# Padding of on-chip buffers in the set-up, retention and attention phases

A Trainium2 kernel in raw Bass, reviewed for correctness before it was run.

## The reference

~~~python
import jax, jax.numpy as jnp
from jax import lax
import numpy as np
D_MODEL = 1024
BATCH = 1
SEQ = 2048
DEPTH = 1
DEC_BATCH = 1
DEC_SEQ = 512
PAST_LEN = 128
MIX_WIDTH = D_MODEL
RET_WIDTH = MIX_WIDTH // 2
RET_HEADS = 4
RET_DK = RET_WIDTH // RET_HEADS
RET_DV = RET_WIDTH // RET_HEADS
RET_CHUNK = 128
MLA_HEADS = 8
MLA_D_NOPE = 64
MLA_D_ROPE = 32
MLA_D_V = (MIX_WIDTH - RET_WIDTH) // MLA_HEADS
MLA_Q_LORA = D_MODEL // 4
MLA_KV_LORA = D_MODEL // 8
MLA_BLOCK_Q = 128
N_EXPERTS = 16
EXPERT_FF = D_MODEL
EC_CAPACITY_FACTOR = 2
ROPE_BASE = 10000.0
LN_EPS = 1e-5
RMS_EPS = 1e-6
DN_ALPHA = (2.0 * DEPTH) ** 0.25
DN_BETA = (8.0 * DEPTH) ** -0.25
IN_COLS = 4 * RET_WIDTH + MLA_Q_LORA + MLA_KV_LORA + MLA_D_ROPE
kernel_name = "hymba_retnet_mla_ec_moe_encoder"
def layer_norm(x, w, b):
    xf = x.astype(jnp.float32)
    mu = jnp.mean(xf, axis=-1, keepdims=True)
    var = jnp.mean(jnp.square(xf - mu), axis=-1, keepdims=True)
    return ((xf - mu) * lax.rsqrt(var + LN_EPS) * w.astype(jnp.float32) + b.astype(jnp.float32)).astype(x.dtype)
def rms_norm(x, w):
    xf = x.astype(jnp.float32)
    ms = jnp.mean(jnp.square(xf), axis=-1, keepdims=True)
    return (xf * lax.rsqrt(ms + RMS_EPS) * w.astype(jnp.float32)).astype(x.dtype)
def rope(x):
    S, d = x.shape[1], x.shape[-1]
    inv = 1.0 / (ROPE_BASE ** (jnp.arange(0, d, 2, dtype=jnp.float32) / d))
    ang = jnp.arange(S, dtype=jnp.float32)[:, None] * inv[None, :]
    shape = (S,) + (1,) * (x.ndim - 3) + (d // 2,)
    cos = jnp.cos(ang).reshape(shape)
    sin = jnp.sin(ang).reshape(shape)
    xf = x.astype(jnp.float32)
    x1, x2 = xf[..., : d // 2], xf[..., d // 2:]
    return jnp.concatenate([x1 * cos - x2 * sin, x2 * cos + x1 * sin], axis=-1).astype(x.dtype)
def retention_one_direction(q, k, v, log_gamma, strict):
    B, H, S, dk = q.shape
    dv = v.shape[-1]
    C = RET_CHUNK
    n = S // C
    qc = q.reshape(B, H, n, C, dk)
    kc = k.reshape(B, H, n, C, dk)
    vc = v.reshape(B, H, n, C, dv)
    pos = jnp.arange(C, dtype=jnp.float32)
    diff = pos[:, None] - pos[None, :]
    mask = (diff > 0) if strict else (diff >= 0)
    decay = jnp.where(mask[None], jnp.exp(log_gamma[:, None, None] * jnp.maximum(diff, 0.0)[None]), 0.0)
    scores = jnp.einsum('bhncd,bhnmd->bhncm', qc, kc) * decay[None, :, None]
    o_intra = jnp.einsum('bhncm,bhnme->bhnce', scores, vc)
    k_w = jnp.exp(log_gamma[:, None] * (C - 1 - pos)[None, :])
    kv = jnp.einsum('bhncd,bhnce->nbhde', kc * k_w[None, :, None, :, None], vc)
    chunk_decay = jnp.exp(log_gamma * C)[None, :, None, None]
    def step(state, kv_c):
        return chunk_decay * state + kv_c, state
    _, prev = lax.scan(step, jnp.zeros((B, H, dk, dv), q.dtype), kv)
    q_w = jnp.exp(log_gamma[:, None] * (pos + 1.0)[None, :])
    o_cross = jnp.einsum('bhncd,nbhde->bhnce', qc * q_w[None, :, None, :, None], prev)
    return (o_intra + o_cross).reshape(B, H, S, dv)
def bidirectional_retention(q, k, v, log_gamma_fwd, log_gamma_bwd):
    fwd = retention_one_direction(q, k, v, log_gamma_fwd, False)
    flip = lambda t: jnp.flip(t, axis=2)
    bwd = flip(retention_one_direction(flip(q), flip(k), flip(v), log_gamma_bwd, True))
    return fwd + bwd
def mla_attention(q_nope, q_rope, k_nope, k_rope, v):
    B, S, H, _ = q_nope.shape
    nb = S // MLA_BLOCK_Q
    scale = (MLA_D_NOPE + MLA_D_ROPE) ** -0.5
    def to_blocks(t):
        return jnp.moveaxis(t.reshape((B, nb, MLA_BLOCK_Q) + t.shape[2:]), 1, 0)
    def block(args):
        qn, qr = args
        s = (jnp.einsum('bqhd,bkhd->bhqk', qn, k_nope)
             + jnp.einsum('bqhd,bkd->bhqk', qr, k_rope)).astype(jnp.float32) * scale
        p = jax.nn.softmax(s, axis=-1).astype(v.dtype)
        return jnp.einsum('bhqk,bkhd->bqhd', p, v)
    out = lax.map(block, (to_blocks(q_nope), to_blocks(q_rope)))
    return jnp.moveaxis(out, 0, 1).reshape(B, S, H * MLA_D_V)
def token_mixer(x, w_in, ret_decay_fwd, ret_decay_bwd, ret_gn_w, mla_q_norm_w, mla_w_uq,
                mla_kv_norm_w, mla_w_ukv, mla_out_norm_w, w_out):
    B, S, _ = x.shape
    proj = x @ w_in
    sizes = [RET_WIDTH, RET_WIDTH, RET_WIDTH, RET_WIDTH, MLA_Q_LORA, MLA_KV_LORA, MLA_D_ROPE]
    offsets = np.cumsum(sizes)[:-1].tolist()
    rq, rk, rv, rg, cq, ckv, kr = jnp.split(proj, offsets, axis=-1)
    rq = rope(rq.reshape(B, S, RET_HEADS, RET_DK))
    rk = rope(rk.reshape(B, S, RET_HEADS, RET_DK)) * (RET_DK ** -0.5)
    rv = rv.reshape(B, S, RET_HEADS, RET_DV)
    to_bhsd = lambda t: jnp.transpose(t, (0, 2, 1, 3)).astype(jnp.float32)
    o = bidirectional_retention(to_bhsd(rq), to_bhsd(rk), to_bhsd(rv),
                                jax.nn.log_sigmoid(ret_decay_fwd.astype(jnp.float32)),
                                jax.nn.log_sigmoid(ret_decay_bwd.astype(jnp.float32)))
    o = jnp.transpose(o, (0, 2, 1, 3))
    mu = jnp.mean(o, axis=-1, keepdims=True)
    var = jnp.mean(jnp.square(o - mu), axis=-1, keepdims=True)
    o = ((o - mu) * lax.rsqrt(var + LN_EPS)).reshape(B, S, RET_WIDTH) * ret_gn_w.astype(jnp.float32)
    ret_out = jax.nn.silu(rg) * o.astype(x.dtype)
    q = (rms_norm(cq, mla_q_norm_w) @ mla_w_uq).reshape(B, S, MLA_HEADS, MLA_D_NOPE + MLA_D_ROPE)
    q_nope, q_rope = q[..., :MLA_D_NOPE], rope(q[..., MLA_D_NOPE:])
    kv = (rms_norm(ckv, mla_kv_norm_w) @ mla_w_ukv).reshape(B, S, MLA_HEADS, MLA_D_NOPE + MLA_D_V)
    k_nope, v = kv[..., :MLA_D_NOPE], kv[..., MLA_D_NOPE:]
    k_rope = rope(kr)
    mla_out = rms_norm(mla_attention(q_nope, q_rope, k_nope, k_rope, v), mla_out_norm_w)
    return jnp.concatenate([ret_out, mla_out], axis=-1) @ w_out
def expert_choice_moe(x2d, w_router, w_gate, w_up, w_down):
    n, D = x2d.shape
    cap = EC_CAPACITY_FACTOR * n // N_EXPERTS
    affinity = jax.nn.softmax((x2d @ w_router).astype(jnp.float32), axis=-1)
    gates, idx = lax.top_k(affinity.T, cap)
    xe = x2d[idx]
    h = jax.nn.silu(jnp.einsum('ecd,edf->ecf', xe, w_gate)) * jnp.einsum('ecd,edf->ecf', xe, w_up)
    ye = jnp.einsum('ecf,efd->ecd', h, w_down) * gates[..., None].astype(x2d.dtype)
    return jnp.zeros_like(x2d).at[idx.reshape(-1)].add(ye.reshape(-1, D))
def encoder_layer(x, w_in, ret_decay_fwd, ret_decay_bwd, ret_gn_w, mla_q_norm_w, mla_w_uq,
                  mla_kv_norm_w, mla_w_ukv, mla_out_norm_w, w_out, ln1_w, ln1_b,
                  w_router, w_gate, w_up, w_down, ln2_w, ln2_b):
    mix = token_mixer(x, w_in, ret_decay_fwd, ret_decay_bwd, ret_gn_w, mla_q_norm_w, mla_w_uq,
                      mla_kv_norm_w, mla_w_ukv, mla_out_norm_w, w_out)
    x = layer_norm(DN_ALPHA * x + mix, ln1_w, ln1_b)
    B, S, D = x.shape
    moe = expert_choice_moe(x.reshape(B * S, D), w_router, w_gate, w_up, w_down).reshape(B, S, D)
    return layer_norm(DN_ALPHA * x + moe, ln2_w, ln2_b)
def setup_inputs(seed: int = 0) -> dict:
    key = jax.random.key(seed)
    ks = jax.random.split(key, 24)
    f32 = jnp.float32
    nrm = lambda k, shape, scale: jax.random.normal(k, shape, f32) * scale
    decay_base = jnp.asarray(np.log(2.0 ** (5 + np.arange(RET_HEADS)) - 1.0), f32)
    return {
        "x_prompt": nrm(ks[0], (BATCH, SEQ, D_MODEL), 1.0),
        "x_sample": nrm(ks[1], (DEC_BATCH, DEC_SEQ, D_MODEL), 1.0),
        "w_in": nrm(ks[2], (DEPTH, D_MODEL, IN_COLS), D_MODEL ** -0.5),
        "ret_decay_fwd": decay_base[None] + nrm(ks[3], (DEPTH, RET_HEADS), 0.1),
        "ret_decay_bwd": decay_base[None] + nrm(ks[4], (DEPTH, RET_HEADS), 0.1),
        "ret_gn_w": 1.0 + nrm(ks[5], (DEPTH, RET_WIDTH), 0.01),
        "mla_q_norm_w": 1.0 + nrm(ks[6], (DEPTH, MLA_Q_LORA), 0.01),
        "mla_w_uq": nrm(ks[7], (DEPTH, MLA_Q_LORA, MLA_HEADS * (MLA_D_NOPE + MLA_D_ROPE)), MLA_Q_LORA ** -0.5),
        "mla_kv_norm_w": 1.0 + nrm(ks[8], (DEPTH, MLA_KV_LORA), 0.01),
        "mla_w_ukv": nrm(ks[9], (DEPTH, MLA_KV_LORA, MLA_HEADS * (MLA_D_NOPE + MLA_D_V)), MLA_KV_LORA ** -0.5),
        "mla_out_norm_w": 1.0 + nrm(ks[10], (DEPTH, MLA_HEADS * MLA_D_V), 0.01),
        "w_out": nrm(ks[11], (DEPTH, MIX_WIDTH, D_MODEL), MIX_WIDTH ** -0.5 * DN_BETA),
        "ln1_w": 1.0 + nrm(ks[12], (DEPTH, D_MODEL), 0.01),
        "ln1_b": nrm(ks[13], (DEPTH, D_MODEL), 0.01),
        "w_router": nrm(ks[14], (DEPTH, D_MODEL, N_EXPERTS), D_MODEL ** -0.5),
        "w_gate": nrm(ks[15], (DEPTH, N_EXPERTS, D_MODEL, EXPERT_FF), D_MODEL ** -0.5),
        "w_up": nrm(ks[16], (DEPTH, N_EXPERTS, D_MODEL, EXPERT_FF), D_MODEL ** -0.5),
        "w_down": nrm(ks[17], (DEPTH, N_EXPERTS, EXPERT_FF, D_MODEL), EXPERT_FF ** -0.5 * DN_BETA),
        "ln2_w": 1.0 + nrm(ks[18], (DEPTH, D_MODEL), 0.01),
        "ln2_b": nrm(ks[19], (DEPTH, D_MODEL), 0.01),
    }
def reference(x_prompt, x_sample, w_in, ret_decay_fwd, ret_decay_bwd, ret_gn_w, mla_q_norm_w, mla_w_uq,
              mla_kv_norm_w, mla_w_ukv, mla_out_norm_w, w_out, ln1_w, ln1_b, w_router, w_gate, w_up,
              w_down, ln2_w, ln2_b):
    y_prompt = x_prompt
    y_sample = x_sample
    for l in range(DEPTH):
        layer_params = (w_in[l], ret_decay_fwd[l], ret_decay_bwd[l], ret_gn_w[l], mla_q_norm_w[l], mla_w_uq[l],
                        mla_kv_norm_w[l], mla_w_ukv[l], mla_out_norm_w[l], w_out[l], ln1_w[l], ln1_b[l],
                        w_router[l], w_gate[l], w_up[l], w_down[l], ln2_w[l], ln2_b[l])
        y_prompt = encoder_layer(y_prompt, *layer_params)
        y_sample = encoder_layer(y_sample, *layer_params)
    return (y_prompt, y_sample)
_drawn_inputs = setup_inputs
def setup_inputs(seed=0):
    import zlib
    import numpy as np
    out = dict(_drawn_inputs(seed))
    spreads = {}
    factors = {'ret_gn_w': 8.0,
     'mla_q_norm_w': 8.0,
     'mla_kv_norm_w': 7.296,
     'mla_out_norm_w': 8.0,
     'ln1_w': 4.835,
     'ln1_b': 5.082,
     'ln2_w': 5.783,
     'ln2_b': 5.681}
    for name, (base, spread) in spreads.items():
        noise = np.random.default_rng([zlib.crc32(name.encode()), seed]).standard_normal(out[name].shape)
        drawn = base * np.exp(spread * noise) if base else spread * noise
        out[name] = __import__('jax').numpy.asarray(drawn.astype(out[name].dtype))
    for name, factor in factors.items():
        out[name] = (out[name] * factor).astype(out[name].dtype)
    return out
~~~

## The kernel before

This version passed the check below.

Parts that the change does not touch are left out, as marked.

~~~python
from contextlib import ExitStack
import concourse.bass as bass
from concourse import mybir
F32 = mybir.dt.float32
F32R = mybir.dt.float32r
BF16 = mybir.dt.bfloat16
I32 = mybir.dt.int32
ALU = mybir.AluOpType
ACT = mybir.ActivationFunctionType
AX = mybir.AxisListType.X
P = 128
D = 1024
DK = D // P
SEQ_P, SEQ_S = 2048, 512
T = SEQ_P + SEQ_S
NT = T // P
NTP = SEQ_P // P
RH, RD = 4, 128
RW = RH * RD
QL, KVL, KR = 256, 128, 32
LAT = QL + KVL + KR
MH, MN, MV = 8, 64, 64
E, FF = 16, 1024
CAP_P, CAP_S = 2 * SEQ_P // E, 2 * SEQ_S // E
ALPHA = 2.0 ** 0.25
LN_EPS, RMS_EPS = 1e-5, 1e-6
RSCALE = float(RD) ** -0.5
MSCALE = float(MN + KR) ** -0.5
C_ID, C_TRI, C_D1, C_D2 = 0, 128, 256, 384
C_POS = 512
C_KEEP = C_POS + 4
C_IOTA = C_KEEP + 2 * NT
C_TOK = C_IOTA + CAP_P
C_W = C_TOK + 2 * NT
def wait_from_one(eng, sem, n):
    if isinstance(n, int) and n <= 0:
        return
    eng.wait_ge(sem, n)
def wait_apart(eng, sem, n, passed):
    eng.wait_ge(sem, n).then_inc(passed, 1)
def mm3(pe, out, a, b, first, last):
    pe.matmul(out, a[0], b[0], start=first, stop=False)
    pe.matmul(out, a[0], b[1], start=False, stop=False)
    return pe.matmul(out, a[1], b[0], start=False, stop=last)
def bc(ap, axis, shape):
    return ap.unsqueeze(axis).to_broadcast(shape)
def wo_raw(c, k):
    return c.shared[:, D * k:D * (k + 1)]
def first_cat(c):
    return c.shared[:, DK * D:DK * D + D]
def feature_weights(c):
    return c.shared[:, 9 * D:9 * D + DK]
class Core:
    def __init__(self, nc, dram):
        self.nc = nc
        self.d = dram
        self.counted = []
    def sem(self, name):
        self.counted.append(self.nc.alloc_semaphore(name))
        return self.counted[-1]
    def clear_semaphores(self):
        self.nc.clear_and_free_semaphores(self.counted)
        self.nc.all_engine_barrier()
        self.counted = []
def setup_phase(c, ctx):
    nc = c.nc
    c.const = ctx.enter_context(nc.sbuf_tensor("const", [P, C_W], F32))
    c.ident = c.const[:, C_ID:C_ID + P]
    c.shared = ctx.enter_context(nc.sbuf_tensor("shared", [P, 9 * D + DK], F32))
    c.psum = ctx.enter_context(nc.psum_tensor("psum", [P, 8, 512], F32))
    c.decayT = ctx.enter_context(nc.sbuf_tensor("decayT", [P, RH, P], F32))
    c.kw = ctx.enter_context(nc.sbuf_tensor("kw", [P, RH, 2], F32))
    c.qw = ctx.enter_context(nc.sbuf_tensor("qw", [P, 2, RH], F32))
    c.cd = ctx.enter_context(nc.sbuf_tensor("cd", [P, 2, RH], F32))
    c.lg = ctx.enter_context(nc.sbuf_tensor("lg", [P, 2, RH], F32))
def split_weights(c, ph, name, src, hi, lo, width, n_stage=2):
    stage = [c.shared[:, width * b:width * (b + 1)] for b in range(n_stage)]
    loaded = [c.sem(f"{name}_loaded{b}") for b in range(n_stage)]
    hi_made, lo_made = c.sem(name + "_hi_made"), c.sem(name + "_lo_made")
    rows = src.rearrange("(k p) n -> k p n", p=P)
    def load(sp):
        for k in range(DK):
            wait_from_one(sp, lo_made, k - n_stage + 1)
            sp.dma_start(stage[k % n_stage], rows[k]).then_inc(loaded[k % n_stage], 16)
    def make_hi(a):
        for k in range(DK):
            a.wait_ge(loaded[k % n_stage], 16 * (k // n_stage + 1))
            a.activation(hi[:, k, :], stage[k % n_stage], ACT.Copy).then_inc(hi_made, 1)
    def make_lo(v):
        for k in range(DK):
            v.wait_ge(hi_made, k + 1)
            v.tensor_tensor(lo[:, k, :], stage[k % n_stage], hi[:, k, :].bitcast(F32), ALU.subtract
                            ).then_inc(lo_made, 1)
    return load, make_hi, make_lo, lo_made
def retention_forward_phase(c):
    nc, d = c.nc, c.d
    W = 3 * RW
    d["xT"] = nc.dram_tensor("xT", (NT, P, 2, D), F32, kind="Internal").ap()
    with ExitStack() as ph:
        sb = lambda n, s, dt=F32: ph.enter_context(nc.sbuf_tensor(n, s, dt))
        w_hi, w_lo = sb("wa_hi", [P, DK, W], F32R), sb("wa_lo", [P, DK, W], F32R)
        load_w, w_make_hi, w_make_lo, w_ready = split_weights(c, ph, "wa", d["w_in"][:, 0:W], w_hi, w_lo, W, 4)
        decays, de, dz, dzz, dacc, dtmp = (sb(n, [P, 2 * RH]) for n in ("dx", "de", "dz", "dzz", "dacc", "dtmp"))
        arg, arg2 = sb("arg", [P, RH, P]), sb("arg2", [P, 6, RH])
        const_in, ln_steps, exps, tables = (c.sem(n) for n in ("const_in", "ln_steps", "exp_steps", "tables"))
        LN_STEPS, ARG_STEPS = 2 + 5 + 20 + 3, 2 * RH + 5
        x = [c.shared[:, (6 + b) * D:(7 + b) * D] for b in range(2)]
        xT = [sb(f"xaT{b}", [P, 2, DK, P], F32R) for b in range(2)]
        x_hi, x_lo = ([t[:, a, :, :] for t in xT] for a in range(2))
        rt = [c.shared[:, 8 * D + 2 * P * b:8 * D + 2 * P * (b + 1)].rearrange("p (a n) -> p a n", a=2) for b in range(2)]
        q = [sb(f"q{b}", [P, RH, RD]) for b in range(2)]
        k_ = [sb(f"k{b}", [P, RH, RD]) for b in range(2)]
        v_ = [sb(f"v{b}", [P, RH, RD]) for b in range(2)]
        vw = [sb(f"vw{b}", [P, RH, 2, RD]) for b in range(2)]
        rot, rot2 = sb("rot", [P, RH, RD]), sb("rot2", [P, RH, RD])
        kT = sb("kT", [P, RH, P])
        probs = sb("probs", [P, RH, P])
        rec = [sb(f"rec{b}", [P, 3, RH, RD]) for b in range(2)]
        state = [sb(f"state{b}", [P, RH, RD]) for b in range(2)]
        decayed, weighted = sb("decayed", [P, RH, RD]), c.shared[:, 8 * D + RW:9 * D].rearrange("p (h e) -> p h e", h=RH)
        x_in = [c.sem(f"a_x_in{b}") for b in range(2)]
        rec_out = [c.sem(f"a_rec_out{b}") for b in range(2)]
        xT_out = [c.sem(f"a_xT_out{b}") for b in range(2)]
        names = ("x_turned x_hi_made x_lo_made q_projected k_projected v_projected q_turning q_rotated k_turning "
                 "k_rotated v_copied v_weighted qk_turned qT_copied kT_copied scored kv_made masked state_decayed "
                 "state_made kvb_copied mixed crossed cross_weighted o_made state_zeroed").split()
        s = {n: c.sem("a_" + n) for n in names}
        ps = c.psum
        rows = d["x"].rearrange("(t p) n -> t p n", p=P)
        rope_rows = d["rope_tok"].rearrange("(t p) n -> t p n", p=P)
        B_Q, B_K, B_V = 2, 3, 4
        flat = lambda ap: ap.rearrange("p h e -> p (h e)")
        def per_tile(eng, body):
            body(0, 0)
            body(1, 1)
            with eng.Fori(1, NT // 2 - 1) as i:
                body(i * 2, 0)
                body(i * 2 + 1, 1)
            body(NT - 2, 0)
            body(NT - 1, 1)
            body(NT, 0)
        def edge(t):
            if isinstance(t, int):
                return t >= 1, t < NT, t + 1 < NT
            return True, True, True
        with nc.Block() as block:
            @block.sync
            def _(sp):
                def load_x(b):
                    sp.dma_start(x[b][:], rows[b]).then_inc(x_in[b], 16)
                    sp.dma_start(rt[b][:].rearrange("p a n -> p (a n)"), rope_rows[b]).then_inc(x_in[b], 16)
                sp.dma_start(decays[:, 0:RH], d["ret_decay_fwd"].partition_broadcast(P)).then_inc(const_in, 16)
                sp.dma_start(decays[:, RH:2 * RH], d["ret_decay_bwd"].partition_broadcast(P)).then_inc(const_in, 16)
                sp.dma_start(c.const[:], d["consts"]).then_inc(const_in, 16)
                load_x(0)
                load_w(sp)
                load_x(1)
                def slot(t, b):
                    before, now, after = edge(t)
                    if not isinstance(t, int) or 0 < t < NT - 1:
                        sp.wait_ge(s["x_turned"], t)
                        sp.wait_ge(s["k_rotated"], t)
# ... lines 163 to 264 left out
            def _(a):
# ... lines 266 to 292 left out
                a.wait_ge(ln_steps, LN_STEPS + ARG_STEPS)
                a.activation(arg[:], arg[:], ACT.Exp).then_inc(exps, 1)
                a.activation(arg2[:], arg2[:], ACT.Exp).then_inc(exps, 1)
                a.wait_ge(exps, 3)
                a.activation(c.decayT[:], arg[:], ACT.Copy, scale=RSCALE).then_inc(tables, 1)
                a.activation(c.kw[:].rearrange("p h a -> p a h"), arg2[:, 0:2, :], ACT.Copy, scale=RSCALE).then_inc(tables, 1)
                a.activation(c.qw[:], arg2[:, 2:4, :], ACT.Copy).then_inc(tables, 1)
                a.activation(c.cd[:], arg2[:, 4:6, :], ACT.Copy).then_inc(tables, 1)
                per_tile(a, slot)
            @block.vector
            def _(v):
# ... lines 304 to 328 left out
                def make_exponents():
                    pos = lambda j: c.const[:, C_POS + j:C_POS + j + 1]
                    for h in range(RH):
                        step(v.tensor_scalar(arg[:, h, :], c.const[:, C_D1:C_D1 + P], c.lg[:, 0, h:h + 1], None, ALU.mult))
                        step(v.scalar_tensor_tensor(out=arg[:, h, :], in0=c.const[:, C_D2:C_D2 + P],
                                                    scalar=c.lg[:, 1, h:h + 1], in1=arg[:, h, :],
                                                    op0=ALU.mult, op1=ALU.add))
                    for j in range(4):
                        step(v.tensor_scalar(arg2[:, j, :], c.lg[:, j % 2, :], pos(j), None, ALU.mult))
                    step(v.tensor_scalar(arg2[:, 4:6, :], c.lg[:], float(P), None, ALU.mult))
                def take_x_lo(t, b):
                    v.wait_ge(s["x_hi_made"], t + 1)
# ... lines 341 to 400 left out
def retention_backward_phase(c, latents):
# ... lines 402 to 405 left out
    LAST = NT + 5
    PREP_BANK = (6, 7, 0, 1)
    d["kn"] = nc.dram_tensor("kn", (2, MH * MN, T), F32, kind="Internal").ap()
    d["kr"] = nc.dram_tensor("kr", (2, KR, T), F32, kind="Internal").ap()
    d["qn"] = nc.dram_tensor("qn", (2, MH * MN, T), F32, kind="Internal").ap()
    d["qr"] = nc.dram_tensor("qr", (2, MH * KR, T), F32, kind="Internal").ap()
    d["v"] = nc.dram_tensor("v", (2, NT, P, MH * MV), F32, kind="Internal").ap()
    with ExitStack() as ph:
        sb = lambda n, s, dt=F32: ph.enter_context(nc.sbuf_tensor(n, s, dt))
# ... lines 415 to 483 left out
        def uq_parts(k, dst):
            h = 2 * (k - DK - 2)
            src = raw[raw_of[k]][:, 0:512].rearrange("p (h k n) -> p h k n", h=2, k=2)
            parts = []
            for g in range(2):
                hh = h + g
                parts.append((src[:, g, :, 0:MN], dst[:, :, hh * MN:(hh + 1) * MN]))
                for a in range(2):
                    at = 512 + 256 * a + KR * hh
                    parts.append((src[:, g, :, MN + KR * a:MN + KR * (a + 1)], dst[:, :, at:at + KR]))
            return parts
        home, uses, used = {}, {}, [0] * 7
        for (u, what), n in pair_no.items():
# ... lines 497 to 889 left out
                            wait_from_one(v, s["rope_summed"], n)
                            v.tensor_tensor(turned2[:], ps[:, prep_bank(item_no[u, what]), :], cos_sin[i % 2][:, 1, :],
                                            ALU.mult).then_inc(s["rope_turned"], 1)
                            v.wait_ge(s["rope_turned"], u - PREP0 + 1)
                            v.tensor_tensor(turned1, turned1, turned2[:], ALU.add).then_inc(s["rope_summed"], 1)
                            m = pair_no[u, what]
                            v.wait_ge(s["pair_hi_made"], m + 1)
                            v.tensor_tensor(pair[home[m]][:, 1, :], turned1, pair[home[m]][:, 0, :].bitcast(F32), ALU.subtract
                                            ).then_inc(s["pair_lo_made"], 1)
NB = T // 512
SLOTS = 4 * 8 + 2
UNITS = 4 * 8 + 2
BLOCK_OF = [j // 8 for j in range(SLOTS)]
PREP_MISC = 2 * NB + 3 + 1
def key_tile(j):
    return 2 * (j % 8) if j < 32 else NTP + 2 * (j - 32)
def head_plan():
    units = [[] for _ in range(SLOTS)]
    misc = [[] for _ in range(SLOTS)]
    def place(start, todo):
        for n, u in enumerate(todo):
            extra = len(todo) - 6
            units[start + (n // 2 if n < 2 * extra else n - extra)].append(u)
    place(0, [(False, 1, r) for r in range(8)])
    place(8, [(False, 2, r) for r in range(8)])
    place(16, [(False, 3, r) for r in range(8)] + [(False, 4, r) for r in range(2)])
    place(24, [(True, 0, r) for r in range(8)])
    for n, j in enumerate((1, 2, 3, 4, 5)):
        misc[j].append(("K", True, n))
    misc[6].append(("row", False, 1))
    misc[9].append(("out", False, 0))
    for n, j in enumerate((10, 11, 12, 13, 15)):
        misc[j].append(("Q", True, n))
    misc[14].append(("row", False, 2))
    misc[17].append(("out", False, 1))
    for n, j in enumerate((18, 19, 20)):
        misc[j].append(("V", True, n))
    misc[22].append(("row", False, 3))
    misc[24].append(("row", False, 4))
    misc[25].append(("out", False, 2))
    misc[30].append(("row", True, 0))
    misc[33].append(("out", False, 3))
    return units, misc
def attention_phase(c, latents):
    nc, d = c.nc, c.d
    ps = c.psum
    KQ = MN + KR
    AHEAD = 14
    LATE = 2
    FIRST = AHEAD - LATE
    TOTAL = MH * SLOTS
    d["max_row"] = nc.dram_tensor("max_row", (2, 512), F32, kind="Internal").ap()
    starts = [(h * SLOTS + 8 * qb, h, qb) for h in range(MH) for qb in range(NB)]
    with ExitStack() as ph:
        sb = lambda n, s, dt=F32: ph.enter_context(nc.sbuf_tensor(n, s, dt))
        qT = [(sb(f"qT_hi{b}", [P, T], F32R), sb(f"qT_lo{b}", [P, T], F32R)) for b in range(2)]
        kT = [(latents[0][:, b, :], latents[1][:, b, :]) for b in range(2)]
        VW = 2 * MV + 2
        vals = [sb(f"v_lo_hi{b}", [P, NT, VW], F32R) for b in range(2)]
        wide = lambda at: at.rearrange("p (z n) -> p z n", z=2)
        added = [wide(latents[4][:, D * b:D * (b + 1)]) for b in range(2)]
        added_up = [sb(f"added_up{b}", [P, 512]) for b in range(2)]
        ones = sb("ones_col", [P, 2])
        p_hi, p_lo = ([wide(latents[2 + a][:, D * b:D * (b + 1)]) for b in range(2)]
                      + [sb(f"p_{n}{b}", [P, 2, 512], F32R)[:] for b in (2, 3)] for a, n in enumerate(("hi", "lo")))
        o_a, o_b = sb("o_a", [P, 512]), sb("o_b", [MV + 1, 512])
        small = sb("small_part", [P, 4])
        o = [sb(f"o_sb{b}", [P, 4, MV]) for b in range(2)]
        mx, den = sb("mx", [P, 8]), sb("den", [P, 4])
        mx4 = [sb(f"mx4_{b}", [P, 4], F32R) for b in range(2)]
        hi_in = [c.sem(f"m_hi_in{b}") for b in range(2)]
        lo_in = [c.sem(f"m_lo_in{b}") for b in range(2)]
        v_in = [c.sem(f"m_v_in{b}") for b in range(2)]
        o_out = [c.sem(f"m_o_out{b}") for b in range(2)]
        rest_in, ahead_in = c.sem("m_rest_in"), c.sem("m_ahead_in")
        AHEAD_LOADS = {SLOTS * (n // 2 + 1) + 22 + 2 * (n % 2): n for n in range(DK)}
        FIRST_CAT = SLOTS * (MH - 1) + 20
        names = ("constant_rows scored hi_made raw_made lo_made mixed unit_scored unit_reduced mx4_made "
                 "o_taken out_turned half_taken small_taken sums_made den_made half_added o_summed o_made p_added p_added_up").split()
        s = {n: c.sem("m_" + n) for n in names}
        row_out = [c.sem(f"m_row_out{b}") for b in range(2)]
        row_in = [c.sem(f"m_row_in{b}") for b in range(2)]
        NBH = NB * MH
        def block_no(g):
            return (g // SLOTS) * NB + BLOCK_OF[g % SLOTS]
        row_slot = {min(g0 + (7 if qb < 4 else 1), TOTAL - 1) - AHEAD + 1: n for n, (g0, h, qb) in enumerate(starts)}
        last_of = [g0 + (7 if qb < 4 else 1) for g0, h, qb in starts]
        turn_slot = {g + 2: n for n, g in enumerate(last_of)}
        out_slot = {g + 3: n for n, g in enumerate(last_of)}
        turn_at = [g + 2 for g in last_of]
        adds_before, n_adds = [], 0
        for g0, h, qb in starts:
            adds_before.append(n_adds)
            n_adds += 7 if qb < 4 else 1
        def wait_p_free(eng, g):
            if g >= 4:
                n = block_no(g - 4)
                eng.wait_ge(s["mixed"], g - 3)
                eng.wait_ge(s["p_added"], adds_before[n] + max(g - 4 - starts[n][0], 1))
        def unit_bank(n):
            return (5, 0, 2)[n % 3] if n < FIRST else 5
        with nc.Block() as block:
            @block.sync
            def _(sp):
                def load(h, i):
                    b, w = h % 2, i // 3 if i < 6 else i - 6
                    rows, rot, heads = slice(MN * h, MN * (h + 1)), slice(KR * h, KR * (h + 1)), slice(MV * h, MV * (h + 1))
                    arrived = (hi_in, lo_in)[w][b]
                    if i in (0, 3):
                        sp.dma_start(kT[b][w][0:MN, :].bitcast(F32), d["kn"][w, rows, :]).then_inc(arrived, 16)
                    elif i in (1, 4):
                        sp.dma_start(qT[b][w][0:MN, :].bitcast(F32), d["qn"][w, rows, :]).then_inc(arrived, 16)
                    elif i in (2, 5):
                        sp.dma_start(qT[b][w][MN:KQ, :].bitcast(F32), d["qr"][w, rot, :]).then_inc(arrived, 16)
                    else:
                        sp.dma_start(vals[b][:, :, MV * (1 - w):MV * (2 - w)].bitcast(F32),
                                     d["v"][w, :, :, heads].rearrange("t p e -> p t e")).then_inc(v_in[b], 16)
                def load_shared(b, w):
                    sp.dma_start(kT[b][w][MN:KQ, :].bitcast(F32), d["kr"][w]).then_inc((hi_in, lo_in)[w][b], 16)
                def turn_row(n):
                    _, h, qb = starts[n]
# ... lines 1011 to 1064 left out
            def _(pe):
# ... lines 1066 to 1101 left out
                def mix(g):
# ... lines 1103 to 1111 left out
                    for z in range(2):
                        pe.matmul(ps[0:MV + 1, 7, :], vals[b][:, key_tile(j) + z, MV:2 * MV + 1], p_lo[g % 4][:, z, :],
                                  start=first and z == 0, stop=last and z == 1)
                    for z in range(2):
                        ins = pe.matmul(ps[:, 4, :], vals[b][:, key_tile(j) + z, 0:2 * MV], p_hi[g % 4][:, z, :],
                                        start=first and z == 0, stop=last and z == 1)
                    ins.then_inc(s["mixed"], 1)
                def turn_out(n, units):
                    pe.wait_ge(s["unit_reduced"], units)
                    pe.wait_ge(s["o_taken"], n + 1)
                    pe.wait_ge(s["p_added_up"], n + 1)
                    wait_from_one(pe, s["o_summed"], n)
                    for q in range(4):
                        pe.transpose(ps[:, 5, q * P:(q + 1) * P], o_a[:, q * P:(q + 1) * P], c.ident)
                    for q in range(4):
                        pe.transpose(ps[:, 6, q * (MV + 1):(q + 1) * (MV + 1)], o_b[:, q * P:(q + 1) * P],
                                     c.const[0:MV + 1, C_ID:C_ID + MV + 1])
                    for q in range(4):
                        at = 4 * (MV + 1) + 2 * q
                        ins = pe.matmul(ps[:, 6, at:at + 1], added_up[n % 2][:, q * P:(q + 1) * P], ones[:, 0:1],
                                        start=True, stop=True)
                    ins.then_inc(s["out_turned"], 1)
                for g in range(-AHEAD, TOTAL + 3):
                    if g in turn_slot:
                        turn_out(turn_slot[g], min(g + AHEAD, TOTAL))
                    if 0 <= g + LATE < TOTAL:
                        score(g + LATE)
                    if g + AHEAD < TOTAL and g not in turn_slot:
                        unit(g + AHEAD)
                    if 0 <= g < TOTAL:
                        mix(g)
                    if g + AHEAD < TOTAL and g in turn_slot:
                        unit(g + AHEAD)
            @block.scalar
            def _(a):
                def exponentials(g):
                    a.wait_ge(s["scored"], g + 1)
                    src = ps[:, 2 * (g % 2):2 * (g % 2) + 2, :]
                    wait_p_free(a, g)
                    a.activation(p_hi[g % 4], src, ACT.Exp, scale=MSCALE).then_inc(s["hi_made"], 1)
                    a.wait_ge(s["hi_made"], g + 1)
                    a.activation(src, src, ACT.Exp, scale=MSCALE).then_inc(s["raw_made"], 1)
                def take_out(n):
                    a.wait_ge(s["mixed"], last_of[n] + 1)
                    wait_from_one(a, s["out_turned"], n)
                    a.activation(o_b[:], ps[0:MV + 1, 7, :], ACT.Copy)
                    a.activation(o_a[:], ps[:, 4, :], ACT.Copy).then_inc(s["o_taken"], 1)
                def take_half(n):
                    a.wait_ge(s["out_turned"], n + 1)
                    if n >= 2:
                        a.wait_ge(o_out[n % 2], 16 * (n // 2))
                    a.activation(o[n % 2][:], ps[:, 5, :].rearrange("p (q e) -> p q e", q=4)[:, :, 0:MV], ACT.Copy
                                 ).then_inc(s["half_taken"], 1)
                for g in range(-AHEAD, TOTAL + 3):
                    if g - 1 in last_of:
                        take_out(last_of.index(g - 1))
                    if g in turn_slot:
                        take_half(turn_slot[g])
                    if 0 <= g + LATE < TOTAL:
                        exponentials(g + LATE)
            @block.gpsimd
            def _(g):
                parts = [(ones[:], 1.0)]
                for b in range(2):
                    parts += [(kT[b][0][KQ:KQ + 1, :], -1.0), (kT[b][1][KQ:KQ + 1, :], 0.0), (qT[b][1][KQ:KQ + 1, :], 0.0),
                              (vals[b][:, :, 2 * MV:VW], 1.0)]
                for n, (part, value) in enumerate(parts):
                    wait_from_one(g, s["constant_rows"], n)
                    g.memset(part.bitcast(F32), value).then_inc(s["constant_rows"], 1)
                adds = 0
                for k, (g0, h, qb) in enumerate(starts):
                    acc = added[k % 2]
                    for at in range(g0 + 1, last_of[k] + 1):
                        g.wait_ge(s["hi_made"], at + 1)
                        if at == g0 + 1:
                            wait_from_one(g, s["p_added_up"], k - 1)
                            so_far = p_hi[g0 % 4].bitcast(F32)
                        else:
                            g.wait_ge(s["p_added"], adds)
                            so_far = acc
                        g.tensor_tensor(acc, so_far, p_hi[at % 4].bitcast(F32), ALU.add).then_inc(s["p_added"], 1)
                        adds += 1
                    g.wait_ge(s["p_added"], adds)
                    wait_from_one(g, s["out_turned"], k - 1)
                    g.tensor_tensor(added_up[k % 2][:], acc[:, 0, :], acc[:, 1, :], ALU.add).then_inc(s["p_added_up"], 1)
            @block.vector
            def _(v):
                def reduce(n):
                    h, j = n // SLOTS, n % SLOTS
                    qb, r = BLOCK_OF[j], j % 8
                    m, bank = block_no(n), unit_bank(n)
                    v.wait_ge(s["unit_scored"], n + 1)
                    if r == 0:
                        wait_from_one(v, s["mx4_made"], m)
                    if qb < 4:
                        v.tensor_reduce(mx[:, r:r + 1], ps[:, bank:bank + 2, :].rearrange("p a n -> p (a n)"), AX, ALU.max
                                        ).then_inc(s["unit_reduced"], 1)
                    else:
                        v.tensor_reduce(mx[:, 2 * r:2 * r + 2], ps[:, bank:bank + 2, :], AX, ALU.max
                                        ).then_inc(s["unit_reduced"], 1)
                    if r == (7 if qb < 4 else 1):
                        v.wait_ge(s["unit_reduced"], n + 1)
                        if m >= 2:
                            v.wait_ge(row_out[m % 2], 16 * (m // 2))
                        if qb < 4:
                            pairs = mx[:].rearrange("p (q z) -> p q z", z=2)
                            v.tensor_reduce(mx4[m % 2][:], pairs, AX, ALU.max).then_inc(s["mx4_made"], 1)
                        else:
                            v.tensor_copy(mx4[m % 2][:], mx[:, 0:4]).then_inc(s["mx4_made"], 1)
                def make_lo(g):
                    v.wait_ge(s["raw_made"], g + 1)
                    wait_from_one(v, s["mixed"], g - 3)
                    v.tensor_tensor(p_lo[g % 4], ps[:, 2 * (g % 2):2 * (g % 2) + 2, :], p_hi[g % 4].bitcast(F32),
                                    ALU.subtract).then_inc(s["lo_made"], 1)
                def take_out(n):
                    a_part = ps[:, 5, :].rearrange("p (q e) -> p q e", q=4)
                    b_part = ps[:, 6, 0:4 * (MV + 1)].rearrange("p (q e) -> p q e", q=4)
                    p_sums = ps[:, 6, 4 * (MV + 1):4 * (MV + 1) + 8].rearrange("p (q e) -> p q e", q=4)
                    out = o[n % 2]
                    v.wait_ge(s["half_taken"], n + 1)
                    v.tensor_copy(small[:], b_part[:, :, MV]).then_inc(s["small_taken"], 1)
# ... lines 1233 to 1250 left out
def output_phase(c, aff):
    nc, d, ps = c.nc, c.d, c.psum
    with ExitStack() as ph:
        sb = lambda n, s, dt=F32: ph.enter_context(nc.sbuf_tensor(n, s, dt))
# ... lines 1255 to 1295 left out
        with nc.Block() as block:
# ... lines 1297 to 1452 left out
            def _(v):
# ... lines 1454 to 1530 left out
                v.tensor_tensor(affv, affv, bc(rtotal[:], 2, [P, NT, E]), ALU.mult)
def routing_phase(c, aff, slot_no, vals):
    c.aff = aff
def moe_phase(c, slot_no, vals):
    nc, d, ps = c.nc, c.d, c.psum
    CH = 2048
    SL = CAP_P + CAP_S
    ST = [(0, P), (1, P), (2, CAP_S)]
    STEPS, CHUNKS = 6, 12
    NF = FF // P
    TURNS = [(0, 3), (0, 6), (1, 1), (1, 3), (1, 5), (1, 7), (2, 1), (2, 3)]
    Y_BANK = [[4, 5, 6], [0, 1, 3]]
    T_BANK = [7, 2]
    FIRST_BANK = [7, 4, 5, 6, 1, 3, 7, 4]
    NTZ = NT + 2
    BITS = 30
    PIECE, PIECES_FROM = 256, 12
    ROWS_P = 96
    BIG = 4096.0
# ... lines 1550 to 1552 left out
    with ExitStack() as ph:
        sb = lambda n, s, dt=F32: ph.enter_context(nc.sbuf_tensor(n, s, dt))
# ... lines 1555 to 1560 left out
        LO = SL + CAP_S
# ... lines 1562 to 1584 left out
        full = sb("full", [P, 2, E])
        ones, tri = sb("ones", [P, P], BF16), sb("tri", [P, P], BF16)
        mask = sb("mask", [P, 2, NTZ, E], BF16)
        places = sb("places", [P, NTZ, E])
# ... lines 1589 to 1596 left out
        HOME = [0, 1, 2, 3, 4, 5, 3, 4, 5, 6, 7, 8, 0, 1, 2, 9, 10, 11, 12, 13, 3, 4, 5]
        xg = halves[5:8]
        last = E - 1
        NB_ROWS, NALL = NT + 3, NT + 6
        NEARLY, NLOADED, NSTEPS = 6, 9, 14
        ADD_SLOT = {(0, 0): 15, (0, 1): 17, (0, 2): 18, (1, 0): 20, (1, 1): 21, (1, 2): 22}
        PART_SLOT = [ADD_SLOT[0, 2] - 1, ADD_SLOT[1, 2] - 1]
# ... lines 1604 to 1642 left out
        with nc.Block() as block:
# ... lines 1644 to 1716 left out
            def _(g):
# ... lines 1718 to 1770 left out
                for n in range(2):
                    g.wait_ge(s["vals_made"], 1 + n)
                    g.tensor_tensor((left1, left2)[n][:], (affv, left1)[n], vals[:, :, :, 2 + n], ALU.subtract
                                    ).then_inc(s["left_made"], 1)
                gather(0)
                experts(g, body)
            @block.tensor
            def _(pe):
                def make_lists(e):
                    pe.wait_ge(s["hots_made"], e + 1)
                    wait_from_one(pe, s["xT_lo_made"], e * DK)
                    for st, n in ST:
                        tiles = range(NTP) if st < 2 else range(NTP, NT)
                        for t in tiles:
                            hot = hot_p[:, t, st * P:(st + 1) * P] if st < 2 else hot_s[:, t - NTP, :]
                            src = vals[:].rearrange("p t e a -> p t (e a)")[:, t, bass.ds(e * 5, 5)]
                            ins = pe.matmul(ps[0:n, 7, st * 8:st * 8 + 5], hot, src, start=t == tiles[0],
                                            stop=t == tiles[-1])
                    ins.then_inc(s["lists_made"], 1)
                def find_places():
# ... lines 1791 to 1800 left out
                    for m in range(2):
                        pe.matmul(ps[:, 1 + m, 0:NTZ * E], tri[:], mask[:, m, :, :].rearrange("p t e -> p (t e)"),
                                  start=True, stop=False, skip_group_check=True)
                        for first, last in ((0, NTP), (NTP + 1, NT + 1)):
                            for t in range(first, last):
                                ins = pe.matmul(ranks(m)[:, t + 1:last + 1, :], ones[:],
                                                bc(mask[:, m, t, :], 1, [P, last - t, E]), start=False,
                                                stop=t == NT, skip_group_check=True)
# ... lines 1809 to 1880 left out
                for k in range(30):
                    pe.matmul(ps[:, 0, :], ones[:], stand_in, start=True, stop=True)
                for k in range(DK):
                    turn(0, k, FIRST_BANK)
                experts(pe, body)
            @block.scalar
            def _(a):
# ... lines 1888 to 1893 left out
                def split_affinities():
                    tok = c.const[:, C_TOK:C_TOK + 2 * NT].rearrange("p (t a) -> p t a", a=2)
                    a.wait_ge(s["aff_turned"], 1)
                    a.activation(affT, ps[:, 5, 0:3 * P], ACT.Copy).then_inc(s["affT_copied"], 1)
                    a.activation(vals[:, :, :, 2], affv, ACT.Copy).then_inc(s["vals_made"], 1)
                    for n in range(2):
                        a.wait_ge(s["left_made"], n + 1)
                        a.activation(vals[:, :, :, 3 + n], (left1, left2)[n][:], ACT.Copy).then_inc(s["vals_made"], 1)
                    for k in range(2):
                        a.activation(vals[:, :, :, k], bc(tok[:, :, k], 2, [P, NT, E]), ACT.Copy
                                     ).then_inc(s["vals_made"], 1)
                def take_turned(e, k, banks=None):
# ... lines 1906 to 2033 left out
            def _(v):
# ... lines 2035 to 2208 left out
                def search():
# ... lines 2210 to 2223 left out
                    for i in range(BITS):
# ... lines 2225 to 2232 left out
                        elif i == 0:
                            v.memset(ones[:], 1.0)
                        elif i == 1:
                            v.tensor_copy(tri[:], c.const[:, C_TRI:C_TRI + P])
# ... lines 2237 to 2288 left out
def build(nc, shapes, phases=99):
    d = {}
    for name, shape in shapes.items():
        d[name] = nc.dram_tensor("in_" + name, shape, F32, kind="ExternalInput").ap()
    d["out"] = nc.dram_tensor("out", (T, D), F32, kind="ExternalOutput").ap()
    d["ret"] = nc.dram_tensor("ret", (NT, P, RW), F32, kind="Internal").ap()
    d["o"] = nc.dram_tensor("o", (NT, P, MH, MV), F32, kind="Internal").ap()
    d["x1"] = nc.dram_tensor("x1", (T, D), F32, kind="Internal").ap()
    d["acc"] = nc.dram_tensor("acc", (T, D), F32, kind="Internal").ap()
    d["rec"] = nc.dram_tensor("rec", (NT, P, 3 * RW), F32, kind="Internal").ap()
    c = Core(nc, d)
    with ExitStack() as ctx:
        setup_phase(c, ctx)
        if phases >= 1:
            retention_forward_phase(c)
        if phases >= 2:
            c.clear_semaphores()
            kv_side = ctx.enter_context(ExitStack())
            lat = [kv_side.enter_context(nc.sbuf_tensor(n, sh, dt)) for n, sh, dt in (
                ("cq_hi", [P, 2, T], F32R), ("cq_lo", [P, 2, T], F32R), ("ckv_hi", [P, T], F32R),
# ... lines 2309 to 2314 left out
        if phases >= 4:
            aff, slot_no = (ctx.enter_context(nc.sbuf_tensor(n, [P, NT * E], F32)) for n in ("aff", "slot_no"))
            vals = ctx.enter_context(nc.sbuf_tensor("vals", [P, NT, E, 5], BF16))
            output_phase(c, aff)
        if phases >= 5:
            routing_phase(c, aff, slot_no, vals)
        if phases >= 6:
            c.clear_semaphores()
            moe_phase(c, slot_no, vals)
        if phases >= 7:
            final_norm_phase(c)
# ... lines 2326 to 2382 left out
~~~

## The change

The change rounds several SBUF allocations up so that the buffers laid out after them start on a coarser boundary. Two eight-float spacers go around `shared`, and the decay-exponent table, the value tiles and the ones column each get a little extra room. The value tiles keep their three-dimensional view by slicing off the pad and rearranging the rest. The arithmetic and the order of instructions are meant to stay as they were.

~~~diff
--- before.py
+++ after.py
@@ -65,9 +65,11 @@
 def setup_phase(c, ctx):
     nc = c.nc
     c.const = ctx.enter_context(nc.sbuf_tensor("const", [P, C_W], F32))
     c.ident = c.const[:, C_ID:C_ID + P]
+    c.before_shared = ctx.enter_context(nc.sbuf_tensor("before_shared", [P, 8], F32))
     c.shared = ctx.enter_context(nc.sbuf_tensor("shared", [P, 9 * D + DK], F32))
+    c.behind_shared = ctx.enter_context(nc.sbuf_tensor("behind_shared", [P, 8], F32))
     c.psum = ctx.enter_context(nc.psum_tensor("psum", [P, 8, 512], F32))
     c.decayT = ctx.enter_context(nc.sbuf_tensor("decayT", [P, RH, P], F32))
     c.kw = ctx.enter_context(nc.sbuf_tensor("kw", [P, RH, 2], F32))
     c.qw = ctx.enter_context(nc.sbuf_tensor("qw", [P, 2, RH], F32))
@@ -100,9 +102,9 @@
         sb = lambda n, s, dt=F32: ph.enter_context(nc.sbuf_tensor(n, s, dt))
         w_hi, w_lo = sb("wa_hi", [P, DK, W], F32R), sb("wa_lo", [P, DK, W], F32R)
         load_w, w_make_hi, w_make_lo, w_ready = split_weights(c, ph, "wa", d["w_in"][:, 0:W], w_hi, w_lo, W, 4)
         decays, de, dz, dzz, dacc, dtmp = (sb(n, [P, 2 * RH]) for n in ("dx", "de", "dz", "dzz", "dacc", "dtmp"))
-        arg, arg2 = sb("arg", [P, RH, P]), sb("arg2", [P, 6, RH])
+        arg, arg2 = sb("arg", [P, RH, P]), sb("arg2", [P, 8, RH])
         const_in, ln_steps, exps, tables = (c.sem(n) for n in ("const_in", "ln_steps", "exp_steps", "tables"))
         LN_STEPS, ARG_STEPS = 2 + 5 + 20 + 3, 2 * RH + 5
         x = [c.shared[:, (6 + b) * D:(7 + b) * D] for b in range(2)]
         xT = [sb(f"xaT{b}", [P, 2, DK, P], F32R) for b in range(2)]
@@ -944,13 +946,13 @@
         sb = lambda n, s, dt=F32: ph.enter_context(nc.sbuf_tensor(n, s, dt))
         qT = [(sb(f"qT_hi{b}", [P, T], F32R), sb(f"qT_lo{b}", [P, T], F32R)) for b in range(2)]
         kT = [(latents[0][:, b, :], latents[1][:, b, :]) for b in range(2)]
         VW = 2 * MV + 2
-        vals = [sb(f"v_lo_hi{b}", [P, NT, VW], F32R) for b in range(2)]
+        vals = [sb(f"v_lo_hi{b}", [P, NT * VW + 8], F32R)[:, 0:NT * VW].rearrange("p (t n) -> p t n", n=VW) for b in range(2)]
         wide = lambda at: at.rearrange("p (z n) -> p z n", z=2)
         added = [wide(latents[4][:, D * b:D * (b + 1)]) for b in range(2)]
         added_up = [sb(f"added_up{b}", [P, 512]) for b in range(2)]
-        ones = sb("ones_col", [P, 2])
+        ones = sb("ones_col", [P, 16])
         p_hi, p_lo = ([wide(latents[2 + a][:, D * b:D * (b + 1)]) for b in range(2)]
                       + [sb(f"p_{n}{b}", [P, 2, 512], F32R)[:] for b in (2, 3)] for a, n in enumerate(("hi", "lo")))
         o_a, o_b = sb("o_a", [P, 512]), sb("o_b", [MV + 1, 512])
         small = sb("small_part", [P, 4])
@@ -1170,9 +1172,9 @@
                     if 0 <= g + LATE < TOTAL:
                         exponentials(g + LATE)
             @block.gpsimd
             def _(g):
-                parts = [(ones[:], 1.0)]
+                parts = [(ones[:, 0:2], 1.0)]
                 for b in range(2):
                     parts += [(kT[b][0][KQ:KQ + 1, :], -1.0), (kT[b][1][KQ:KQ + 1, :], 0.0), (qT[b][1][KQ:KQ + 1, :], 0.0),
                               (vals[b][:, :, 2 * MV:VW], 1.0)]
                 for n, (part, value) in enumerate(parts):
~~~

## The check

The check is the build for the chip, then a run in the instruction-level simulator with its race detector on. The run must end, and the outputs must be finite and agree with the reference within bounds. The ways it can end:

A. it passes
B. a data race: two accesses to the same memory (SBUF, PSUM or DRAM) that nothing orders, a PSUM bank conflict among them
C. a semaphore race: a wait that different increments can meet, or an increment or clear that is not ordered with a wait and can change what the wait sees
D. deadlock or hang: instructions wait on each other for ever, whether the build finds the cycle, the simulator stops, or the run times out
E. NaN or inf turns up in an output or on the way
F. wrong values: finite, but they differ from the reference by more than the check allows
G. a read of memory that was never written or still holds another tile's data, or an access out of bounds
H. the build refuses the kernel: no space, an operand or instruction that the hardware rules do not allow, or a check of the builder such as low-precision accumulation
I. the chip stops the program with an error

## The review, before the run

No semaphore, loop or wait changes in this diff. The risk lies in whole-tensor accesses of buffers that grew, in views whose type changed, and in space.

**`arg2`, [P, 6, RH] to [P, 8, RH]: least trusted.**
- The vector engine writes it in `make_exponents`. `arg2[:, j, :]` for `j in range(4)` fills rows 0 to 3, and `arg2[:, 4:6, :]` fills rows 4 and 5.
- `ARG_STEPS = 2 * RH + 5` is 13: eight steps for `arg`, four for rows 0 to 3, and one for rows 4 and 5. No counted exponent step is left for rows 6 and 7, and the diff adds no memset.
- The scalar engine waits with `a.wait_ge(ln_steps, LN_STEPS + ARG_STEPS)` and then runs `a.activation(arg2[:], arg2[:], ACT.Exp)`. That operand is the whole tensor, now 32 floats per partition, of which only 24 were written.
- The last eight floats per partition have never been written. This is the first phase, so no earlier tensor can have left finite data there. The simulator holds NaN in them, and the Trainium skill's "ScalarE: Activation LUTs" gives NaN as the result of exp on NaN.
- The later readers take `arg2[:, 0:2, :]`, `arg2[:, 2:4, :]` and `arg2[:, 4:6, :]`. The NaN therefore never reaches `kw`, `qw`, `cd` or an output. The fault is the read itself, plus a NaN written on the way.
- The order is sound: the wait covers all 13 steps, but it cannot cover bytes that no step writes.
- The omitted vector lines could hide an initialiser. Nothing in the old code needed one, because all six rows were written.

**`ones`, [P, 2] to [P, 16].**
- The memset was narrowed to `ones[:, 0:2]`, so columns 2 to 15 stay unwritten.
- The visible reader is the matmul in `turn_out`, with `ones[:, 0:1]`, which is covered.
- This is the treatment that `arg2` did not get. A whole-tensor use in omitted lines is possible but unlikely.

**`vals`, now a sliced and rearranged view.**
- NT * VW is 20 * 130 = 2600, and the allocation is 2608. `[:, 0:NT * VW]` followed by `p (t n) -> p t n` with n = 130 gives the same [P, 20, 130] shape and strides as before.
- The loads index `vals[b][:, :, MV * (1 - w):MV * (2 - w)]`, and the matmuls use `MV:2 * MV + 1` and `0:2 * MV`. All stay inside 130.
- The memset covers `2 * MV:VW`, and the two loads cover 0 to 127. The eight pad floats are never addressed.
- Slicing followed by `rearrange` is already used on `c.shared`, and `bitcast` is already used on views. Safe.

**`before_shared` and `behind_shared`.** Nothing shown reads or writes them. `c.shared` keeps its size and every offset into it. Safe.

**Semaphores.** The list of constant memsets has the same length, so `constant_rows` counts the same. `exps` still gets the same increments. No wait can starve because of this diff.

**Races and PSUM.** No new access to a shared region appears. The extra eight floats of `arg2` are read and written by one instruction only. PSUM is untouched.

**Space.**
- The spacers cost 64 bytes per partition throughout and `arg2` another 32 in the first phase. `vals` and `ones` add 64 and 56 in attention.
- The visible tensors of the forward phase sum to about 206,700 bytes: 98,304 for the two weight halves, 36,896 for `shared`, and the rest smaller.
- The Trainium skill's "SBUF — State Buffer" gives about 208 KiB usable, or 212,992 bytes, so that phase still fits. The expert phase is mostly hidden and could be tight, but it grows by only 64 bytes.

**Numerics.** Every value that reaches an output is computed from the same elements as before, so a finite wrong result has no source.

The doubt that remains is how the exp over the unwritten tail is reported. It may be refused as a read of unwritten memory, flagged as a NaN on the way, or tolerated because nothing consumes it.

Chances: A 0.13, B 0.01, C 0.01, D 0.01, E 0.31, F 0.01, G 0.45, H 0.06, I 0.01.

Forecast: G

## The result

The version read memory that it had not written, or went out of bounds.

~~~text
RuntimeError: Attempt to read data for sbuf tensor arg2 (id: 24) accessed memory that's partially uninitialized
~~~

## The repair

A later version passed the same check. Against the failing version:

~~~diff
--- before.py
+++ after.py
@@ -62,19 +62,19 @@
         self.nc.clear_and_free_semaphores(self.counted)
         self.nc.all_engine_barrier()
         self.counted = []
 def setup_phase(c, ctx):
     nc = c.nc
     c.const = ctx.enter_context(nc.sbuf_tensor("const", [P, C_W], F32))
     c.ident = c.const[:, C_ID:C_ID + P]
     c.before_shared = ctx.enter_context(nc.sbuf_tensor("before_shared", [P, 8], F32))
     c.shared = ctx.enter_context(nc.sbuf_tensor("shared", [P, 9 * D + DK], F32))
-    c.behind_shared = ctx.enter_context(nc.sbuf_tensor("behind_shared", [P, 8], F32))
+    c.behind_shared = ctx.enter_context(nc.sbuf_tensor("behind_shared", [P, 24], F32))
     c.psum = ctx.enter_context(nc.psum_tensor("psum", [P, 8, 512], F32))
     c.decayT = ctx.enter_context(nc.sbuf_tensor("decayT", [P, RH, P], F32))
     c.kw = ctx.enter_context(nc.sbuf_tensor("kw", [P, RH, 2], F32))
     c.qw = ctx.enter_context(nc.sbuf_tensor("qw", [P, 2, RH], F32))
     c.cd = ctx.enter_context(nc.sbuf_tensor("cd", [P, 2, RH], F32))
     c.lg = ctx.enter_context(nc.sbuf_tensor("lg", [P, 2, RH], F32))
 def split_weights(c, ph, name, src, hi, lo, width, n_stage=2):
     stage = [c.shared[:, width * b:width * (b + 1)] for b in range(n_stage)]
     loaded = [c.sem(f"{name}_loaded{b}") for b in range(n_stage)]
@@ -97,22 +97,23 @@
 def retention_forward_phase(c):
     nc, d = c.nc, c.d
     W = 3 * RW
     d["xT"] = nc.dram_tensor("xT", (NT, P, 2, D), F32, kind="Internal").ap()
     with ExitStack() as ph:
         sb = lambda n, s, dt=F32: ph.enter_context(nc.sbuf_tensor(n, s, dt))
         w_hi, w_lo = sb("wa_hi", [P, DK, W], F32R), sb("wa_lo", [P, DK, W], F32R)
         load_w, w_make_hi, w_make_lo, w_ready = split_weights(c, ph, "wa", d["w_in"][:, 0:W], w_hi, w_lo, W, 4)
         decays, de, dz, dzz, dacc, dtmp = (sb(n, [P, 2 * RH]) for n in ("dx", "de", "dz", "dzz", "dacc", "dtmp"))
-        arg, arg2 = sb("arg", [P, RH, P]), sb("arg2", [P, 8, RH])
+        arg, arg2 = sb("arg", [P, RH, P]), sb("arg2", [P, 6, RH])
         const_in, ln_steps, exps, tables = (c.sem(n) for n in ("const_in", "ln_steps", "exp_steps", "tables"))
         LN_STEPS, ARG_STEPS = 2 + 5 + 20 + 3, 2 * RH + 5
         x = [c.shared[:, (6 + b) * D:(7 + b) * D] for b in range(2)]
+        sb("before_xaT", [P, 8])
         xT = [sb(f"xaT{b}", [P, 2, DK, P], F32R) for b in range(2)]
         x_hi, x_lo = ([t[:, a, :, :] for t in xT] for a in range(2))
         rt = [c.shared[:, 8 * D + 2 * P * b:8 * D + 2 * P * (b + 1)].rearrange("p (a n) -> p a n", a=2) for b in range(2)]
         q = [sb(f"q{b}", [P, RH, RD]) for b in range(2)]
         k_ = [sb(f"k{b}", [P, RH, RD]) for b in range(2)]
         v_ = [sb(f"v{b}", [P, RH, RD]) for b in range(2)]
         vw = [sb(f"vw{b}", [P, RH, 2, RD]) for b in range(2)]
         rot, rot2 = sb("rot", [P, RH, RD]), sb("rot2", [P, RH, RD])
         kT = sb("kT", [P, RH, P])
~~~

## Which parts matter

Each of these was run through the same check:

- only the part of the repair at lines 71 to 71 (from `c.behind_shared = ctx.enter_context(nc.sbuf_tensor("behind_shared", [P`) of the failing version: read memory that it had not written, or went out of bounds, as before
- only the part of the repair at lines 106 to 106 (from `arg, arg2 = sb("arg", [P, RH, P]), sb("arg2", [P, 8, RH])`) of the failing version: passed the check
- only the part of the repair at lines 110 to 110 (from `xT = [sb(f"xaT{b}", [P, 2, DK, P], F32R) for b in range(2)]`) of the failing version: read memory that it had not written, or went out of bounds, as before

## Why

The diff enlarges the decay-exponent table from `[P, 6, RH]` to `[P, 8, RH]`. With `RH = 4` that is 32 floats per partition where there were 24. The instructions that fill the table and those that read it are left as they were.

**What is written.** `make_exponents` writes `arg2[:, j, :]` for `j in range(4)`, which covers rows 0 to 3. It then writes `arg2[:, 4:6, :]`, which covers rows 4 and 5. In the lines printed above, nothing writes rows 6 and 7 before the Exp. Those rows are 2 * 4 = 8 floats, or 32 bytes per partition.

**What is read.** The scalar engine runs `a.activation(arg2[:], arg2[:], ACT.Exp)`. The operand `arg2[:]` means the whole tensor at whatever size it was allocated. In the version before, that was exactly the six written rows. After the change it takes in rows 6 and 7 as well.

**Order of events.** The scalar engine passes `a.wait_ge(ln_steps, LN_STEPS + ARG_STEPS)` once the 13 exponent steps have completed, and exponentiates `arg`. The Exp over `arg2[:]` then reads 24 written floats and 8 unwritten ones per partition. This mixture fits the words "partially uninitialized" in the message, which also names `arg2`. The wait is sufficient for every step that exists, so this is a matter of coverage and not of ordering.

**What the repair does.** It has three parts, and the runs separate them.

- `arg, arg2 = sb("arg", [P, RH, P]), sb("arg2", [P, 6, RH])` passes the check when applied alone. The allocation again matches the rows that are written, so `arg2[:]` names only initialised memory. This cures the fault: no unwritten byte is read any more, and no memset has been added to satisfy the checker.
- `c.behind_shared` widened to `[P, 24]` fails as before when applied alone. It changes a spacer that nothing shown reads or writes.
- `sb("before_xaT", [P, 8])` also fails as before when applied alone. It is an unused spacer of 8 floats, the same amount that `arg2` gave up, allocated after `arg2` and before `xT`. It moves the padding out of a buffer that is read whole and into a tensor of its own.

So the two spacers have nothing to do with the failure. What they gain in placement is not shown by any run here.

Two other repairs would fit the code. One narrows the Exp to `arg2[:, 0:6, :]` on both operands and keeps the larger allocation. The other fills rows 6 and 7 before the Exp. Both are not run.

**What is not settled.** The message names the tensor and not the instruction. Among the printed lines the Exp is the only reader that reaches rows 6 and 7: the later copies take `0:2`, `2:4` and `4:6`. The left-out lines of that phase cannot be excluded as a second reader, though the single-line repair would cover a whole-tensor reader there too.

## On a chip

Probably no harm on a chip: ACTIVATE works element by element, and the printed readers of `arg2` after the Exp take rows 0 to 5 only, so whatever the unwritten rows held would not reach `kw`, `qw` or `cd`. This rests on the code and on the per-element evaluation described in the Trainium skill's "ScalarE activation tables: per-element evaluation and per-set limits"; a chip run is not shown.

## The review in hindsight

The forecast of G was right, and the cause was named exactly. The deciding step set the rows written against the rows read: "That operand is the whole tensor, now 32 floats per partition, of which only 24 were written."

The review then followed the later slices and concluded "The fault is the read itself, plus a NaN written on the way", which left G and E far ahead of F, with G first. It also saw that `ones` had its memset narrowed to `ones[:, 0:2]` while `arg2` got no matching treatment. That contrast pointed straight at the line whose reversal alone passes.

The 0.31 left on E kept open that the run might get past the read to the result of the Exp, and the tool stopped at the read of `arg2`.

## What to carry to other kernels

When padding is added by enlarging an allocation, search for every use of that tensor as a whole (`name[:]`), because each one silently grows with it. For each such use, add up the rows that the writers cover and compare the total with the new shape. Semaphore counts will not reveal the gap: here the wait covered all 13 steps and eight floats per partition were still unwritten. Padding placed in a separate tensor that nothing reads leaves the shapes of the operands as they were, and the repaired version, which did this in place of enlarging `arg2`, passed.
